# A change to a kernel

A Trainium2 kernel in raw Bass. Each change is traced through the code before it is run; then its result is given, and at the end why.

## The inputs

From the reference program:

~~~python
D_MODEL = 1024
BATCH = 1
SEQ = 512
DEPTH = 1
D_MIX = D_MODEL
M_HEADS = 4
M_HEAD_DIM = 128
D_MLSTM = M_HEADS * M_HEAD_DIM
D_GMLP = D_MIX - D_MLSTM
G_GROUPS = 4
G_DIM = D_GMLP // G_GROUPS
CHUNK = 128
CONV_K = 4
N_EXPERTS = 32
TOP_K = 4
D_FF = D_MODEL
SWIGLU_LIMIT = 7.0
SWIGLU_ALPHA = 1.702
MOE_BLOCK = 128
EPS = 1e-6
PROJ_SIZES = (D_MLSTM, D_MLSTM, D_MLSTM, D_MLSTM, M_HEADS, M_HEADS, D_GMLP, D_GMLP)
D_PROJ = sum(PROJ_SIZES)
kernel_name = "hybrid_mlstm_gmlp_moe"
_drawn_inputs = setup_inputs
def setup_inputs(seed: int = 0) -> dict:
    key = jax.random.key(seed)
    ks = jax.random.split(key, 24)
    nrm = lambda k, shape, s: jax.random.normal(k, shape, jnp.float32) * s
    L = DEPTH
    return {
        "x": nrm(ks[0], (BATCH, SEQ, D_MODEL), 1.0),
        "norm1_gain": 1.0 + nrm(ks[1], (L, D_MODEL), 0.05),
        "w_in": nrm(ks[2], (L, D_MODEL, D_PROJ), D_MODEL ** -0.5),
        "conv_qk": nrm(ks[3], (L, CONV_K, 2 * D_MLSTM), CONV_K ** -0.5),
        "b_igate": nrm(ks[4], (L, M_HEADS), 0.1),
        "b_fgate": jnp.linspace(3.0, 6.0, M_HEADS, dtype=jnp.float32)[None] + nrm(ks[5], (L, M_HEADS), 0.1),
        "mlstm_norm_gain": 1.0 + nrm(ks[6], (L, M_HEADS, M_HEAD_DIM), 0.05),
        "gmlp_ln_gain": 1.0 + nrm(ks[7], (L, D_GMLP), 0.05),
        "w_spatial": nrm(ks[8], (L, G_GROUPS, CHUNK, CHUNK), CHUNK ** -0.5),
        "b_spatial": 1.0 + nrm(ks[9], (L, G_GROUPS, CHUNK), 0.1),
        "gmlp_out_gain": 1.0 + nrm(ks[10], (L, D_GMLP), 0.05),
        "w_out": nrm(ks[11], (L, D_MIX, D_MODEL), D_MIX ** -0.5),
        "norm2_gain": 1.0 + nrm(ks[12], (L, D_MODEL), 0.05),
        "w_router": nrm(ks[13], (L, D_MODEL, N_EXPERTS), D_MODEL ** -0.5),
        "b_router": nrm(ks[14], (L, N_EXPERTS), 0.01),
        "w_up": nrm(ks[15], (L, N_EXPERTS, D_MODEL, 2 * D_FF), D_MODEL ** -0.5),
        "b_up": nrm(ks[16], (L, N_EXPERTS, 2 * D_FF), 0.02),
        "w_down": nrm(ks[17], (L, N_EXPERTS, D_FF, D_MODEL), D_FF ** -0.5),
        "b_down": nrm(ks[18], (L, N_EXPERTS, D_MODEL), 0.02),
        "final_gain": 1.0 + nrm(ks[19], (D_MODEL,), 0.05),
    }
def setup_inputs(seed=0):
    import zlib
    import numpy as np
    out = dict(_drawn_inputs(seed))
    spreads = {}
    factors = {'b_igate': 64.0, 'b_up': 6.246, 'b_down': 7.218}
    for name, (base, spread) in spreads.items():
        noise = np.random.default_rng([zlib.crc32(name.encode()), seed]).standard_normal(out[name].shape)
        drawn = base * np.exp(spread * noise) if base else spread * noise
        out[name] = __import__('jax').numpy.asarray(drawn.astype(out[name].dtype))
    for name, factor in factors.items():
        out[name] = (out[name] * factor).astype(out[name].dtype)
    return out
~~~

## The kernel

This version passes the check below. Parts that the changes do not touch are left out, as marked.

~~~python
import concourse.bass as bass
from concourse import mybir
from contextlib import ExitStack
f32 = mybir.dt.float32
f16 = mybir.dt.float16
i32 = mybir.dt.int32
u32 = mybir.dt.uint32
ALU = mybir.AluOpType
ACT = mybir.ActivationFunctionType
AXX = mybir.AxisListType.X
P = 128
T = 512
D = 1024
NT = T // P
NK = D // P
H = 4
HD = 128
DH = H * HD
NE = 32
TOPK = 4
BT = 32
NBMAX = T * TOPK // BT + NE
NROW = (T + BT) * H
YROW = (T * TOPK + BT) * H
QC = D // H
# ... lines 26 to 29 left out
def hybrid_layer(nc, x, norm1_gain, w_in, conv_qk, b_igate, b_fgate, mlstm_norm_gain, gmlp_ln_gain,
# ... lines 31 to 33 left out
    with ctx:
# ... lines 35 to 40 left out
        hres = nc.dram_tensor("hres", (NROW, QC), f32, kind="Internal").ap()
# ... lines 42 to 52 left out
        ident = sb("ident", [P, P])
# ... lines 54 to 57 left out
        base_tab = sb("base_tab", [P, NE + 4], i32)
        idx_g = sb("idx_g", [P, 1], u32)
# ... lines 60 to 66 left out
        xg, xT, ysb = m(QC), m(QC), m(QC)
# ... lines 68 to 88 left out
        R = W[1]
# ... lines 90 to 119 left out
        VG, VGG, QG, KG, UG, OG = range(6)
        wo = W[0][:, UPH:2 * UPH].rearrange("p (k n) -> p k n", k=NK)
        S = W[0][:, 2 * UPH:3 * UPH]
        xres = S[:, 0:4096].rearrange("p (c n) -> p c n", c=NT)
        hcat = S[:, 4096:8192].rearrange("p (c n) -> p c n", c=NT)
        vsqj = G[:, 2056:2568]
        sq1k = misc[:, 0:1024]
        wsp_src = ug[:, 0, :].rearrange("p (g s) -> p g s", g=H)
        rows_src = ug[0:60, 1, 0:P]
# ... lines 129 to 134 stand in the diff
            off[0] += n
            return W[0][:, off[0] - n:off[0]]
        yput = [tail(QC), tail(QC)]
        put = [tail(T), tail(T)]
        tok_row, tok_row_i = tail(T), tail(T).bitcast(i32)
        put_i, put_f = tail(2).bitcast(u32), tail(2)
        st_f = tail(4)
# ... lines 142 to 154 left out
        OH = r(512).rearrange("p (c k e) -> p c k e", c=NT, k=TOPK)
        tabs0 = off[0]
        OHD = r(512).rearrange("p (c k e) -> p c k e", c=NT, k=TOPK)
# ... lines 158 to 164 left out
        places = r(128).rearrange("p (c e) -> p c e", c=NT)
# ... lines 166 to 179 left out
        before, heavier, turnb, turn = r(36), r(32), r(32), r(4)
# ... lines 181 to 191 left out
        gain_q = R[:, 15896:16152]
        rk = R[:, 16152:16176]
        pick = [R[:, 16176:16304].rearrange("p (c t) -> p c t", c=NT), r(128).rearrange("p (c t) -> p c t", c=NT)]
# ... lines 195 to 198 left out
        B = [ctx.enter_context(nc.psum_tensor(f"B{i}", [P, 512], f32)) for i in range(8)]
        acc = [(B[1], B[2]), (B[3], B[4]), (B[6], B[7]), (B[0], B[5])]
        s_tile = sems("s_tile", NT)
        s_place, s_atp, s_order = sem("s_place"), sem("s_atp"), sem("s_order")
        s_gb, s_gtab, s_small_tab, s_spread, s_g32 = (sem("s_gb"), sem("s_gtab"), sem("s_small_tab"), sem("s_spread"),
                                                      sem("s_g32"))
        s_rows, s_wg, s_small, s_late = sem("s_rows"), sem("s_wg"), sem("s_small"), sem("s_late")
        s_grp = sems("s_grp", 6)
# ... lines 207 to 209 left out
        s_rT, s_vq = sem("s_rT"), sems("s_vq", 4)
# ... lines 211 to 226 left out
        s_trash = sem("s_trash")
        s_rc, s_v8, s_ex = sem("s_rc"), sem("s_v8"), sem("s_ex")
        s_mk, s_cnt, s_bb, s_ug, s_tabs, s_tab = (sem("s_mk"), sem("s_cnt"), sem("s_bb"), sem("s_ug"), sem("s_tabs"),
                                                  sem("s_tab"))
# ... lines 231 to 237 stand in the diff
        s_bz, s_buc, s_bdc = sem("s_bz"), sem("s_buc"), sem("s_bdc")
        m_xg, m_xT = sem("m_xg"), sem("m_xT")
        m_u = sems("m_u", 4)
        m_z, m_gl, m_sg, m_lc, m_t, m_act, m_aT = (sem(n) for n in ("m_z", "m_gl", "m_sg", "m_lc", "m_t", "m_act",
                                                                   "m_aT"))
        m_yh = sem("m_yh")
        m_y, m_yb, m_ys, m_sc, m_is, m_ig = sem("m_y"), sem("m_yb"), sem("m_ys"), sem("m_sc"), sem("m_is"), sem("m_ig")
        f_sq, f_out, f_sum = sem("f_sq"), sem("f_out"), sem("f_sum")
        f_y, f_r = sem("f_y"), sem("f_r")
        f_put, f_acc, f_placed = s_pick, s_out, s_tabs
# ... lines 248 to 252 left out
            def link(ins):
                n[0] += 1
                ins.then_inc(ch[name], 1)
                eng.wait_ge(ch[name], n[0])
# ... lines 257 to 262 left out
        def load_piece(eng, par, n, e):
            half_third = slice(PIECE * (n % 2), PIECE * (n % 2 + 1))
# ... lines 265 to 267 left out
        def load_bias_up(eng, par, e):
            src = b_up[0, e].rearrange("e (g j c) -> (e j) g c", j=H, c=QC)
            eng.dma_start(bias_up[par][0:P:BT, :].rearrange("p (g c) -> p g c", c=QC), src).then_inc(s_bu[par], 16)
# ... lines 271 to 275 left out
        def _(sp):
            def load_x(c):
                sp.dma_start(xin[:, c, :], x[0, P * c:P * (c + 1), :]).then_inc(s_tile[c], 16)
            def load_group(slot, c0):
                sp.dma_start(grp[slot], wcols(c0)).then_inc(s_grp[slot], 16)
            load_x(0)
            for n in range(4):
                sp.dma_start(grp[VG][:, 2 * n:2 * n + 2, :], wcols(1024)[:, 2 * n:2 * n + 2, :]).then_inc(s_vq[n], 16)
# ... lines 284 to 293 left out
            sp.dma_start(NM.rearrange("p h c t -> p (h c t)"),
                         nmrow.rearrange("(a h) t -> a (h t)", a=1).broadcast_to([P, H * T])).then_inc(s_nm, 16)
            sp.wait_ge(s_proj, 12)
            sp.dma_start(wo, w_out[0].rearrange("(k p) n -> p k n", p=P)).then_inc(s_wo, 16)
            sp.dma_start(yrow[0:T * TOPK * H, :].rearrange("(p r) (a n) -> p (r a) n", p=P, n=128),
                         yzero.unsqueeze(1).broadcast_to([P, T * TOPK * H * 2 // P, 128])).then_inc(s_yclear, 16)
            sp.wait_ge(s_p, NT * H)
            sp.dma_start(wr, w_router[0].rearrange("(k p) n -> p k n", p=P)).then_inc(s_n2row, 16)
            sp.dma_start(rb, b_router.broadcast_to([P, NE])).then_inc(s_n2row, 16)
            sp.wait_ge(s_proj, 24)
            for c in range(NT):
                sp.dma_start(xres[:, c, :], x[0, P * c:P * (c + 1), :]).then_inc(s_xres, 16)
# ... lines 306 to 311 left out
            for n in range(2):
                sp.dma_start(n2row[n], norm2_gain[:, 512 * n:512 * (n + 1)].broadcast_to([P, 512])).then_inc(s_n2row, 16)
            sp.wait_ge(s_bz, 1)
            for par in range(2):
                load_bias_up(sp, par, slice(par, par + 1))
                load_bias_dn(sp, par, slice(par, par + 1))
# ... lines 318 to 336 left out
            def next_expert(i, par, halves):
                e = bass.ts(sp.value_load(order_tab[0:1, bass.ts(2 * i + par, 1)], min_val=0, max_val=NE - 1), 1)
                done = sp.value_load(base_tab[0:1, bass.ts(2 * i + (par - 1), 1)], min_val=1, max_val=NBMAX - 1)
                for n in range(6):
                    if halves or n % 2 == 1:
                        sp.wait_ge((*m_u, m_yh, m_y)[n], done)
                        sp.nop(nofuse=True)
                    if n == 3:
                        sp.wait_ge(m_z, done)
                        sp.nop(nofuse=True)
# ... lines 347 to 351 left out
                sp.wait_ge(m_ys, done)
                sp.nop(nofuse=True)
# ... lines 354 to 356 left out
            with sp.Fori(2, NE // 2) as i:
                for par in range(2):
                    next_expert(i, par, False)
            done = sp.value_load(base_tab[0:1, NE - 1:NE], min_val=NE - 1, max_val=NBMAX - 2)
            written = sp.value_load(base_tab[0:1, NE + 2:NE + 3], min_val=NE - 2, max_val=NBMAX - 3)
            def places(c):
                rows = slice(P * H * TOPK * c, P * H * TOPK * (c + 1))
# ... lines 364 to 391 stand in the diff
            link = chained(pool, "pool")
            link(pool.memset(half[:], -0.5))
            link(pool.memset(ident[:], 0.0))
            pool.affine_select(out=ident[:], in_=ident[:], compare_op=ALU.not_equal, fill=1.0, base=0,
# ... lines 396 to 404 left out
            def rstd(col, n, done):
                link(pool.tensor_scalar(col, col, 1.0 / n, EPS, ALU.mult, ALU.add))
                pool.tensor_tensor(col, col, half[:, 0:col.shape[1]], ALU.pow).then_inc(done, 1)
            for c in range(NT):
                pool.wait_ge(s_xsq, c + 1)
                rstd(st[:, c:c + 1], D, s_xr)
# ... lines 411 to 429 left out
            pool.memset(misc[:, BIAS0:BIAS0 + 2 * (512 + QC)], 0.0).then_inc(s_bz, 1)
            pool.iota(iota_i, pattern=[[1, NBMAX]], base=0, channel_multiplier=0).then_inc(s_rc, 1)
            pool.iota(tokm_i, pattern=[[TOPK * P, NT], [1, TOPK]], base=-TOPK * T, channel_multiplier=TOPK)\
# ... lines 433 to 442 left out
            pool.dma_start(hsrow[T * H:NROW, :], zrow).then_inc(s_trash, 16)
            for c in range(NT):
                pool.wait_ge(s_h2, c + 1)
                rstd(st[:, 40 + c:41 + c], D, s_hr)
# ... lines 447 to 450 left out
            pool.memset(ysb, 0.0).then_inc(m_yb, 1)
            pool.wait_ge(s_tab, 2)
            total = pool.value_load(base_tab[0:1, NE:NE + 1], min_val=NE, max_val=NBMAX - 1)
            written = pool.value_load(base_tab[0:1, NE + 3:NE + 4], min_val=NE - 2, max_val=NBMAX - 3)
            def gather(g):
                pool.tensor_copy(idx_g[:], idx_tab[:, bass.ts(g, 1)]).then_inc(m_ig, 1)
# ... lines 457 to 463 stand in the diff
                pool.wait_ge(m_is, g + 1)
# ... lines 465 to 471 stand in the diff
            gather(3)
            pool.wait_ge(s_ytab, 1)
            pool.wait_ge(s_yclear, 16)
            scatter(0)
            with pool.Fori(4, written + 3) as g:
                pool.wait_ge(m_xT, g)
                pool.nop(nofuse=True)
                gather(g)
                pool.wait_ge(m_sc, 16 * (g - 3))
                pool.nop(nofuse=True)
                scatter(g - 3)
            pool.wait_ge(m_y, written + 1)
            pool.nop(nofuse=True)
            pool.iota(tok_row_i, pattern=[[1, T]], base=0, channel_multiplier=0).then_inc(s_rc, 1)
            with pool.If_lt(pool.to_reg(written + 2), pool.to_reg(total)):
                with pool.Fori(written + 3, total + 1) as g:
                    pool.wait_ge(m_xT, g)
                    pool.nop(nofuse=True)
                    gather(g)
                    pool.wait_ge(m_sc, 16 * (g - 3))
                    pool.nop(nofuse=True)
                    scatter(g - 2)
            for c in range(NT):
                pool.wait_ge(f_sq, c + 1)
                rstd(st_f[:, c:c + 1], D, f_r)
        @block.scalar
        def _(act):
            link = chained(act, "act")
            rows = rows_src
            for r0, n, src in ((0, 8, norm1_gain[0].rearrange("(k p) -> k p", p=P)), (8, 4, mlstm_norm_gain[0]),
# ... lines 502 to 504 left out
                act.dma_start(rows[r0:r0 + n, :], src).then_inc(s_rows if r0 == 0 else s_small, 16)
            for c in range(NT):
                act.wait_ge(s_tile[c], 16)
                act.activation(qkT[:, 2 * c:2 * c + 2, :], xin[:, c, :].rearrange("p (a n) -> p a n", a=2), ACT.Square,
                               accum_out=st[:, c:c + 1]).then_inc(s_xsq, 1)
            act.dma_start(bg[:, 0:4], b_igate.broadcast_to([P, H])).then_inc(s_gb, 16)
            act.dma_start(bg[:, 4:8], b_fgate.broadcast_to([P, H])).then_inc(s_gb, 16)
            act.dma_start(lng, gmlp_ln_gain.broadcast_to([P, DH])).then_inc(s_small, 16)
# ... lines 513 to 547 left out
            def squares_gating(c):
                act.wait_ge(s_hg, c + 1)
                after_squares()
                act.activation(vsqj, hcat[:, c, DH:D], ACT.Square, accum_out=st[:, 20 + c:21 + c]).then_inc(s_hsq, 1)
# ... lines 552 to 567 left out
            def squares_h(c):
# ... lines 569 to 571 left out
                act.activation(sq1k, xres[:, c, :], ACT.Square, accum_out=st[:, 40 + c:41 + c]).then_inc(s_h2, 1)
# ... lines 573 to 576 left out
                rows = slice(P * H * c, P * H * (c + 1))
                act.dma_start(hsrow[rows, :].rearrange("(p j) n -> p (j n)", j=H), HS[:, c % 2, :])\
                    .then_inc(s_rowst[c % 2], 16)
                act.dma_start(hres[rows, :].rearrange("(p j) n -> p (j n)", j=H), xres[:, c, :]).then_inc(s_hst, 16)
# ... lines 581 to 594 left out
                squares_h(c)
            act.wait_ge(s_v8, 1)
            act.activation(gate, gate, ACT.Exp).then_inc(s_ex, 1)
            act.wait_ge(s_ug, 1)
# ... lines 599 to 607 stand in the diff
                    .then_inc(f_sq, 1)
        @block.vector
        def _(dve):
            link = chained(dve, "dve")
# ... lines 612 to 616 left out
            for c in range(NT):
                for hf in range(2):
                    i = 2 * c + hf
                    dve.wait_ge(s_xT, i + 1)
                    V.tensor_tensor(xnT[:, 4 * hf:4 * hf + 4, P * c:P * (c + 1)],
                                    B[6 + hf][:].rearrange("p (k t) -> p k t", k=4),
                                    rowsT[:, 4 * hf:4 * hf + 4].unsqueeze(2).broadcast_to([P, 4, P]), ALU.mult)\
                        .then_inc(s_xTe, 1)
            V.tensor_reduce(fold4, ident[:].rearrange("p (a n) -> p n a", a=4)[:, 0:8, :], AXX, ALU.add)
# ... lines 626 to 646 left out
            def conv(f):
                dve.wait_ge(s_qev, f + 1)
                for j in range(4):
                    w = rowsT[:, 24 + 8 * j + f:25 + 8 * j + f]
                    if j == 0:
                        ins = V.tensor_scalar(qkT[:, f, :], qkpre[:, f, 0:T], w, None, ALU.mult)
# ... lines 653 to 770 left out
            def heads_norm(c):
# ... lines 772 to 779 left out
                V.tensor_tensor(hc, hc, neg.unsqueeze(2).broadcast_to([P, H, HD]), ALU.add).then_inc(s_xc, 1)
# ... lines 781 to 794 left out
            def residual(c, n):
# ... lines 796 to 798 left out
                s = slice(512 * n, 512 * (n + 1))
                V.tensor_tensor(xres[:, c, s], B[n][:], xres[:, c, s], ALU.add).then_inc(s_h, 1)
# ... lines 801 to 804 left out
            def second_gain(c, n):
# ... lines 806 to 811 left out
                V.tensor_tensor(by_group(HS[:, c % 2, :], n), by_row(xres[:, c, 512 * n:512 * (n + 1)]),
                                by_row(n2row[n]), ALU.mult).then_inc(s_hpre, 1)
            def norm_evac(c):
                for hf in range(2):
                    dve.wait_ge(s_nT, 2 * c + hf + 1)
                    V.tensor_tensor(hnT[:, c % 2, 4 * hf:4 * hf + 4, :], B[4 + hf][:].rearrange("p (k t) -> p k t", k=4),
                                    n2g[:, 4 * hf:4 * hf + 4].unsqueeze(2).broadcast_to([P, 4, P]), ALU.mult)\
                        .then_inc(s_nTe, 1)
            def top_experts(c):
# ... lines 821 to 831 left out
                link(V.tensor_copy(idxf[:, c, :], i8[:, c, 0:TOPK]))
                link(V.tensor_tensor(OH[:, c], iota_f[:, 0:NE].unsqueeze(1).broadcast_to([P, TOPK, NE]),
                                     idxf[:, c, :].unsqueeze(2).broadcast_to([P, TOPK, NE]), ALU.is_equal))
# ... lines 835 to 838 left out
            def one_hots(to, place, tiles):
                n = tiles.stop - tiles.start
                link(V.tensor_tensor(to, lanes.unsqueeze(1).broadcast_to([P, n, BT]),
# ... lines 842 to 847 stand in the diff
                one_hots(pick[0][:, 0:3, :], rk[:, 0:3], slice(0, 3))
            def heads(c):
                numerators(c)
# ... lines 851 to 861 left out
            def routing_constants():
# ... lines 863 to 869 left out
                link(V.tensor_scalar(partf[:, 3:4], partf[:, 1:2], float(T * TOPK * H), None, ALU.add))
# ... lines 871 to 875 left out
                link(V.tensor_reduce(fold32, ident[:].rearrange("p (a n) -> p n a", a=4), AXX, ALU.add))
                V.tensor_copy(spread16, fold32.unsqueeze(1).broadcast_to([P, H, BT]))
                V.tensor_copy(spread, fold32.unsqueeze(1).broadcast_to([P, H, BT]))
            for c in range(NT):
# ... lines 880 to 887 left out
                if c == 1:
                    second_gain(0, 0)
                    second_gain(0, 1)
                    for j in range(H):
                        q = slice(BT * j, BT * (j + 1))
                        for n in range(2):
                            V.tensor_copy(gain_q[q, P * n:P * (n + 1)].rearrange("p (r i) -> p r i", r=4),
# ... lines 895 to 909 left out
            V.tensor_tensor(gate, v8[:, :, 0:TOPK], v8[:, :, 0:1].broadcast_to([P, NT, TOPK]), ALU.subtract)\
# ... lines 911 to 913 left out
            V.tensor_scalar(pick[0][:, 3, :], lanes, rk[:, 3:4], st[:, 43:44], ALU.is_equal, ALU.mult).then_inc(s_pick, 1)
            V.tensor_scalar(rk[:, 16:17], B[1][:, 96:97], BT + 0.5, None, ALU.is_gt)
            link(V.tensor_scalar(cnt_i[0:NE, 1:2], B[1][0:NE, 64:65], float(BT - 1), None, ALU.add))
            link(V.tensor_scalar(cnt_i[0:NE, 2:3], cnt_i[0:NE, 1:2], 5, None, ALU.logical_shift_right))
            link(V.tensor_scalar(cnt[0:NE, 4:5], cnt_i[0:NE, 2:3], 1.0, None, ALU.max))
            link(V.tensor_scalar(late[0:NE, 0:1], cnt[0:NE, 4:5], float(NE), late[0:NE, 1:2], ALU.mult, ALU.add))
# ... lines 920 to 926 stand in the diff
            dve.wait_ge(s_rank, 2)
            rank = B[5][0:NE, 64:65]
            V.tensor_scalar(turn[0:NE, 0:1], rank, 2.0, -1.0, ALU.mult, ALU.add)
# ... lines 930 to 940 left out
            one_hots(pick[1], rk[:, 12:16], slice(0, NT))
            dve.wait_ge(s_bb, 1)
            link(V.tensor_scalar(bbs[:, 0:NE], B[1][:, 0:NE], float(BT), None, ALU.mult))
            link(V.tensor_tensor(places, ranks, bbs[:, 0:NE].unsqueeze(1).broadcast_to([P, NT, NE]), ALU.add))
            link(V.tensor_tensor(OHD, OH, places.unsqueeze(2).broadcast_to([P, NT, TOPK, NE]), ALU.mult))
# ... lines 946 to 952 left out
            slots = iota16[:, 0:BT].unsqueeze(1).broadcast_to([P, 16, BT])
            blocks = iota16.unsqueeze(1).broadcast_to([P, 16, NBMAX])
            lo_b, hi_b = lo16.unsqueeze(2).broadcast_to([P, 16, BT]), hi16.unsqueeze(2).broadcast_to([P, 16, NBMAX])
            V.tensor_tensor(G16, blocks, hi_b, ALU.is_equal).then_inc(s_ug, 1)
            link(V.tensor_tensor(U16, slots, lo_b, ALU.is_equal))
            V.tensor_tensor(UT16, U16, tokm.unsqueeze(2).broadcast_to([P, NT * TOPK, BT]), ALU.mult).then_inc(s_ug, 1)
# ... lines 959 to 963 left out
            link(V.tensor_reduce(gsum, gate, AXX, ALU.add))
            link(V.reciprocal(grec, gsum))
            link(V.tensor_tensor(gate, gate, grec.unsqueeze(2).broadcast_to([P, NT, TOPK]), ALU.mult))
# ... lines 967 to 984 stand in the diff
            V.tensor_copy(gate_s, B[1][:, 0:NBMAX]).then_inc(s_small_tab, 1)
            dve.wait_ge(s_spread, 1)
            V.tensor_scalar(rowf, B[4][:, 0:NBMAX], 0.0, partf[:, 2:3], ALU.is_equal, ALU.mult)
            link(V.tensor_scalar(tok_i, B[4][:, 0:NBMAX], float(T * TOPK), None, ALU.add))
# ... lines 989 to 991 left out
            V.scalar_tensor_tensor(idx_y, B[4][:, 0:NBMAX], float(H), rowf, ALU.mult, ALU.add).then_inc(s_ytab, 1)
            dve.wait_ge(s_spread, 2)
            V.tensor_copy(gate_tab[:, 1:NBMAX + 1], B[6][:, 0:NBMAX]).then_inc(s_gtab, 1)
# ... lines 995 to 1013 left out
            def block_out(g, par, to=ysb, copied=None):
                dve.wait_ge(m_y, g)
                if to is ysb:
                    dve.wait_ge(m_is, g if copied is None else copied)
                V.tensor_tensor(to, B[5][:, 0:QC], bias_dn[par], ALU.add).then_inc(m_yb, 1)
                dve.wait_ge(m_yb, g + 1)
                V.tensor_scalar(to, to, gate_tab[:, bass.ts(g, 1)], None, ALU.mult).then_inc(m_ys, 1)
            def places_of(n, g):
                link(V.tensor_scalar(put_i[:, n:n + 1], idx_tab[:, bass.ts(g, 1)], 2, None, ALU.logical_shift_right))
                link(V.tensor_copy(put_f[:, n:n + 1], put_i[:, n:n + 1]))
                V.tensor_scalar(put[n], tok_row, put_f[:, n:n + 1], None, ALU.is_equal).then_inc(f_put, 1)
            def act_turn(g, lead):
                if lead:
                    dve.wait_ge(m_y, g)
                dve.wait_ge(m_act, g + 1)
                V.transpose(aT, z[:, 0:256]).then_inc(m_aT, 1)
            def x_turn(g):
                dve.wait_ge(m_xg, 16 * (g - 1))
                V.transpose(xT, xg).then_inc(m_xT, 1)
            def expert(par, i, first, last, out_first=False):
                lead = not isinstance(first, int)
                if lead:
                    dve.wait_ge(s_bu[par], 16 * i + 16)
                    dve.nop(nofuse=True)
                    V.stream_shuffle(bias_up[par], bias_up[par], [0] * BT).then_inc(s_buc, 1)
                    dve.wait_ge(s_buc, 2 * i + (par + 1))
                    dve.nop(nofuse=True)
                if out_first:
                    block_out(first, 1 - par, to=yput[0])
# ... lines 1043 to 1051 left out
                dve.nop(nofuse=True)
                V.stream_shuffle(bias_dn[par], bias_dn[par], [0] * BT).then_inc(s_bdc, 1)
                dve.wait_ge(s_bdc, 2 * i + (par + 1))
                dve.nop(nofuse=True)
                with dve.If_lt(dve.to_reg(first + 1), dve.to_reg(last)):
                    with dve.Fori(first + 1, last) as g:
# ... lines 1058 to 1060 left out
            def base(e):
                return dve.value_load(base_tab[0:1, bass.ts(e, 1)], min_val=1, max_val=NBMAX - 1)
            expert(0, 0, 0, base(1))
            expert(1, 0, base(1), base(2))
            with dve.Fori(1, NE // 2 - 1) as i:
# ... lines 1066 to 1069 left out
            total = dve.value_load(base_tab[0:1, NE:NE + 1], min_val=NE, max_val=NBMAX - 1)
            def sums(c):
                dve.wait_ge(f_rows[c], 32)
                ins = V.tensor_tensor(yfin[:, c, 0:D], yfin[:, c, 0:D], yfin[:, c, D:2 * D], ALU.add)
                if c < 2:
                    link(ins)
                    ins = V.tensor_tensor(yfin[:, c, 0:D], yfin[:, c, 0:D], yfin[:, c, 2 * D:3 * D], ALU.add)
                link(ins)
            def add_rest(c):
                dve.wait_ge(f_acc, ACC0 + c + 1)
                for hf in range(2):
                    s = slice(512 * hf, 512 * (hf + 1))
# ... lines 1082 to 1087 stand in the diff
            block_out(total, 1, to=yput[1])
            sums(0)
            sums(1)
            add_rest(0)
            dve.wait_ge(s_late, 16)
# ... lines 1093 to 1102 left out
        def _(pe):
            mm = nc.tensor.matmul
            def project(n, lhs, rhs, slot):
                pe.wait_ge(s_grp[slot], 16)
# ... lines 1107 to 1112 left out
                for k in range(NK):
                    ins = mm(B[n % 2][:], lhs(k), rhs(k), start=(k == 0), stop=(k == NK - 1))
# ... lines 1115 to 1118 left out
            for _ in range(5):
                mm(B[4][:, 0:P], ident[:], ident[:], start=True, stop=True)
            pe.wait_ge(s_rows, 16)
            nc.tensor.transpose(B[5][:, 0:8], rows_src[0:8, :], ident[0:8, 0:8]).then_inc(s_rT, 1)
            def turn_x(c):
                pe.wait_ge(s_tile[c], 16)
                for hf in range(2):
                    if c >= 1:
                        pe.wait_ge(s_xTe, 2 * c + hf - 1)
                    for k in range(4):
                        ins = nc.tensor.transpose(B[6 + hf][:, P * k:P * (k + 1)],
                                                  xin[:, c, P * (4 * hf + k):P * (4 * hf + k + 1)], ident[:])
                    ins.then_inc(s_xT, 1)
            turn_x(0)
            for c in range(NT):
                if c >= 2:
                    pe.wait_ge(s_pev, c - 1)
                for k in range(NK):
                    if k % 4 == 0:
                        pe.wait_ge(s_xTe, 2 * c + k // 4 + 1)
                    if c == 0 and k % 2 == 0:
                        pe.wait_ge(s_vq[k // 2], 16)
# ... lines 1141 to 1150 left out
            nc.tensor.transpose(B[3][:, 0:60], rows_src, ident[0:60, 0:60]).then_inc(s_rT, 1)
# ... lines 1152 to 1155 left out
            for f in range(8):
# ... lines 1157 to 1163 left out
                if f == 1:
                    pe.wait_ge(s_lf, 1)
                    pe.wait_ge(s_const, 5)
                    mm(B[5][:, 0:16], tri, lf, start=True, stop=True).then_inc(s_btok, 1)
# ... lines 1168 to 1261 left out
            def router_turn(c):
                if c >= 1:
                    pe.wait_ge(s_nTe, 2 * c)
                for hf in range(2):
                    pe.wait_ge(s_h, 2 * c + hf + 1)
                    for k in range(4):
                        ins = nc.tensor.transpose(B[4 + hf][:, P * k:P * (k + 1)],
                                                  xres[:, c, P * (4 * hf + k):P * (4 * hf + k + 1)], ident[:])
                    ins.then_inc(s_nT, 1)
            def router_strips(c):
                if c == 0:
                    pe.wait_ge(s_n2row, 64)
                for k in range(NK):
# ... lines 1275 to 1277 left out
                    ins = mm(B[6][BT * a:BT * (a + 1), 0:P], wr[:, k, :], hnT[:, c % 2, k, :], start=(k < 4), stop=(k >= 4))
                ins.then_inc(s_strip, 1)
            def router_fold(c):
# ... lines 1281 to 1285 left out
                mm(B[7][:, 0:NE], strips, fold32, start=True, stop=True).then_inc(s_lg, 1)
# ... lines 1287 to 1307 left out
                project_out(c)
            router_turn(NT - 1)
            router_strips(NT - 1)
# ... lines 1311 to 1320 stand in the diff
                for _ in range(n):
                    mm(B[4][:, 0:128], ident[:], wr[:, 0:4, :], start=True, stop=True)
            pe.wait_ge(s_pick, 1)
# ... lines 1324 to 1327 left out
            for c in range(NT):
                mm(B[1][0:NE, 64:65], Mk16[:, c, :], ones16[:, 0:1], start=(c == 0), stop=(c == NT - 1))
            for c in range(NT):
                ins = mm(B[1][:, 96:97], ones16, Mk16[:, c, 0:1], start=(c == 0), stop=(c == NT - 1))
            ins.then_inc(s_cnt, 1)
            def late_rows():
                pe.wait_ge(s_ranked, 1)
                mm(B[5][0:NE, 0:NE], nbb[0:NE, P:P + NE], ident[0:NE, 0:NE], start=True, stop=True).then_inc(s_rank, 1)
            def place_ranks():
                pe.wait_ge(s_ranked, 2)
                mm(B[5][0:NE, 64:65], heavier[0:NE, 0:NE], ones[0:NE, 0:1], start=True, stop=True).then_inc(s_rank, 1)
            def place_turns():
                pe.wait_ge(s_ranked, 3)
                mm(B[5][0:NE, 128:128 + NE], turnb[0:NE, 0:NE], ident[0:NE, 0:NE], start=True, stop=True)\
                    .then_inc(s_rank, 1)
            def bases():
                pe.wait_ge(s_ranked, 4)
                mm(B[1][:, 0:NE], nbb[0:NE, 0:P], before[0:NE, 0:NE], start=True, stop=True).then_inc(s_bb, 1)
                mm(B[6][0:NE, 0:1], before[0:NE, 0:NE], ones[0:NE, 0:1], start=True, stop=True).then_inc(s_place, 1)
            def order():
                pe.wait_ge(s_atp, 1)
                mm(B[7][:, 0:NE + 1], nbb[0:NE, 0:P], behind[0:NE, 0:NE + 1], start=True, stop=True)
                mm(B[7][:, 64:64 + NE], expb[0:NE, :], atp[0:NE, 0:NE], start=True, stop=True).then_inc(s_order, 1)
            def table(U, G, bank):
                for a in range(NT * TOPK):
                    s = a % 4
                    ins = mm(B[bank][BT * s:BT * (s + 1), 0:NBMAX], U[:, a, :], G[:, a, :], start=(a < 4), stop=(a >= 12))
                ins.then_inc(s_tabs, 1)
            def spread_table(n, sp, small, bank):
                pe.wait_ge(s_small_tab, n)
                mm(B[bank][:, 0:NBMAX], sp.rearrange("p j t -> p (j t)"), small, start=True, stop=True)\
                    .then_inc(s_spread, 1)
            def between(k):
# ... lines 1361 to 1364 left out
                elif k == 4:
                    pe.wait_ge(s_pick, 3)
                    pick_rows(1, range(NT)).then_inc(s_picked, 1)
            busy(3)
            pe.wait_ge(s_pick, 2)
# ... lines 1370 to 1374 left out
            def in_halves(loaded):
                return isinstance(loaded, int) and loaded in (16, 32)
            def block_up(g, par, before, loaded):
# ... lines 1378 to 1380 left out
                for k in range(NK):
                    if loaded is not None and k % (2 if in_halves(loaded) else 4) == 0:
                        pe.wait_ge(s_w[par][k // 2], loaded)
                        pe.nop(nofuse=True)
                    for j in range(H):
                        ins = mm(B[0][BT * j:BT * (j + 1), :].rearrange("p (g n) -> p g n", g=2),
                                 xT[:, BT * k:BT * (k + 1)], up(par)[:, k, :, QC * j:QC * (j + 1)],
# ... lines 1388 to 1392 left out
            def block_down(g, par, loaded):
                pe.wait_ge(m_aT, g)
                pe.wait_ge(m_yb, g)
                for q in range(NK):
                    if loaded is not None and q % (4 if in_halves(loaded) else 8) == 0:
                        pe.wait_ge(s_w[par][4 + q // 4], loaded)
                        pe.nop(nofuse=True)
                    for j in range(H):
                        ins = mm(B[5][BT * j:BT * (j + 1), 0:QC], aT[:, BT * q:BT * (q + 1)],
                                 down(par)[:, q, QC * j:QC * (j + 1)], start=(q == 0), stop=(q == NK - 1))
                    if q % 4 == 3:
                        ins.then_inc(m_yh if q == 3 else m_y, 1)
            def put_rows(n, tiles, done):
                for early in (0, 1):
                    for c in tiles:
                        for j in (early, early + 2):
                            q = slice(BT * j, BT * (j + 1))
                            ins = mm(acc[c][j // 2][:, QC * (j % 2):QC * (j % 2 + 1)], put[n][q, P * c:P * (c + 1)],
                                     yput[n][q, :], start=(n == 0 and early == 0), stop=False)
                    ins.then_inc(f_placed, 1)
                    pe.wait_ge(f_placed, PLACED0 + done + early + 1)
            def add_tile(c, rows, stop):
                for hf in range(2):
                    ins = mm(acc[c][hf][:], ident[:], rows[:, 512 * hf:512 * (hf + 1)], start=False, stop=stop)
                return ins
            def add_residual(c):
# ... lines 1419 to 1425 stand in the diff
                if out_first:
                    block_down(first, 1 - par, 16 * i + 16 * par)
                block_up(first, par, lead, 16 * i + 16)
                if out_first:
                    pe.wait_ge(m_ys, first)
# ... lines 1431 to 1438 stand in the diff
                    tables()
                    last = base(1)
                with pe.If_lt(pe.to_reg(first + 1), pe.to_reg(last)):
                    with pe.Fori(first + 1, last) as g:
                        block_up(g, par, True, None)
                        block_down(g, par, 16 * i + 16)
            def base(e):
                return pe.value_load(base_tab[0:1, bass.ts(e, 1)], min_val=1, max_val=NBMAX - 1)
            def tables():
                pe.wait_ge(s_ug, 2)
                table(UT16, G16, 5)
                order()
# ... lines 1451 to 1461 left out
            with pe.Fori(2, NE // 2 - 1) as i:
# ... lines 1463 to 1466 left out
            total = pe.value_load(base_tab[0:1, NE:NE + 1], min_val=NE, max_val=NBMAX - 1)
            block_down(total, 1, 16 * (NE // 2))
            pe.wait_ge(m_ys, total)
            pe.nop(nofuse=True)
            pe.wait_ge(m_z, total)
# ... lines 1472 to 1482 stand in the diff
                add_place(c, 3, True).then_inc(f_acc, 1)
_INS = ["x", "norm1_gain", "w_in", "conv_qk", "b_igate", "b_fgate", "mlstm_norm_gain", "gmlp_ln_gain",
        "w_spatial", "b_spatial", "gmlp_out_gain", "w_out", "norm2_gain", "w_router", "b_router",
        "w_up", "b_up", "w_down", "b_down", "final_gain"]
_OUTS = [((1, T, D), "float32")]
# ... lines 1488 to 1504 left out
~~~

## The check

Each version is built for the chip and then run in the instruction-level simulator with its race detector on. The run must end, and the outputs must be finite and agree with the reference within bounds. A version can fail by a data race, a semaphore race, a deadlock, NaN or inf, wrong values, a read of memory that it has not written, or a refusal by the build. The simulator fills memory that was never written with NaN and refuses most reads of bytes that still belong to an earlier tile.

## Change 1, to the kernel above

~~~diff
--- before.py
+++ after.py
@@ -129,6 +129,7 @@
         rspread = ug[:, 2, :]
         yfin = W[0][:, 0:16384].rearrange("p (c n) -> p c n", c=NT)
         hfin = W[0][:, 16384:20480].rearrange("p (c n) -> p c n", c=NT)
+        scaled = yfin[:, NT - 1, 2 * D:3 * D]
         grow = W[0][:, 20480:21504]
         off[0] = 21504
         def tail(n):
@@ -231,7 +232,7 @@
         s_w = [sems(f"s_w{par}_", 6) for par in range(2)]
         s_ranked, s_rank = sem("s_ranked"), sem("s_rank")
         s_yclear = sem("s_yclear")
-        f_rows, f_rest = s_vq, s_grp[QG]
+        f_rows, f_rest, f_last = s_vq, s_grp[QG], s_grp[KG]
         s_n2row, s_ytab = sem("s_n2row"), sem("s_ytab")
         s_hpre, s_hst, s_pick, s_picked = sem("s_hpre"), sem("s_hst"), sem("s_pick"), sem("s_picked")
         s_bu, s_bd = sems("s_bu", 2), sems("s_bd", 2)
@@ -364,28 +365,19 @@
                 return yrow[rows, :].rearrange("(p r) n -> p (r n)", r=H * TOPK)
             def load_rows(c):
                 sp.dma_start(yfin[:, c, :], places(c)).then_inc(f_rows[c], 16)
-            def load_residual(c):
-                rows = slice(P * H * c, P * H * (c + 1))
-                sp.dma_start(hfin[:, c, :], hres[rows, :].rearrange("(p j) n -> p (j n)", j=H)).then_inc(s_tile[c], 16)
             sp.wait_ge(m_u[3], done)
             sp.nop(nofuse=True)
             sp.wait_ge(m_sc, 16 * written)
             sp.nop(nofuse=True)
-            load_rows(0)
-            sp.wait_ge(m_y, done)
-            sp.nop(nofuse=True)
-            load_residual(0)
-            load_residual(1)
-            load_rows(1)
-            load_residual(2)
-            load_residual(3)
-            sp.dma_start(grow, final_gain.rearrange("(a n) -> a n", a=1).broadcast_to([P, D])).then_inc(s_late, 16)
-            load_rows(2)
-            sp.dma_start(yfin[:, 3, 0:3 * D], places(3)[:, 0:3 * D]).then_inc(f_rows[3], 16)
-            sp.dma_start(yfin[:, 3, 3 * D:4 * D], places(3)[:, 3 * D:4 * D]).then_inc(f_rest, 16)
+            for c in range(NT - 1):
+                load_rows(c)
+            sp.dma_start(yfin[:, 3, 0:2 * D], places(3)[:, 0:2 * D]).then_inc(f_rows[3], 16)
+            sp.dma_start(yfin[:, 3, 2 * D:3 * D], places(3)[:, 2 * D:3 * D]).then_inc(f_rest, 16)
+            sp.dma_start(yfin[:, 3, 3 * D:4 * D], places(3)[:, 3 * D:4 * D]).then_inc(f_last, 16)
             for c in range(NT):
                 sp.wait_ge(f_y, c + 1)
-                sp.dma_start(out[0, P * c:P * (c + 1), :], yfin[:, c, 0:D]).then_inc(f_out, 16)
+                sp.dma_start(out[0, P * c:P * (c + 1), :], yfin[:, c, 0:D] if c < NT - 1 else scaled)\
+                    .then_inc(f_out, 16)
             sp.wait_ge(f_out, 16 * NT)
         @block.gpsimd
         def _(pool):
@@ -457,7 +449,8 @@
                 pool.wait_ge(m_ig, g - 1)
                 pool.nop(nofuse=True)
                 pool.indirect_dma_start(out=xg, out_offset=None, in_=hsrow,
-                                        in_offset=bass.IndirectOffsetOnAxis(ap=idx_g[:, 0:1], axis=0))\
+                                        in_offset=bass.IndirectOffsetOnAxis(ap=idx_g[:, 0:1], axis=0),
+                                        bounds_check=T * H - 1, oob_is_err=False)\
                     .then_inc(m_xg, 16)
             def scatter(g):
                 pool.tensor_copy(idx_s[:], idx_y[:, bass.ts(g, 1)]).then_inc(m_is, 1)
@@ -465,7 +458,8 @@
                 pool.wait_ge(m_ys, g + 1)
                 pool.nop(nofuse=True)
                 pool.indirect_dma_start(out=yrow, out_offset=bass.IndirectOffsetOnAxis(ap=idx_s[:, 0:1], axis=0),
-                                        in_=ysb, in_offset=None).then_inc(m_sc, 16)
+                                        in_=ysb, in_offset=None, bounds_check=T * TOPK * H - 1, oob_is_err=False)\
+                    .then_inc(m_sc, 16)
             pool.wait_ge(m_xT, 2)
             gather(2)
             pool.wait_ge(m_xT, 3)
@@ -599,9 +593,20 @@
             act.activation(G32, G16, ACT.Copy).then_inc(s_g32, 1)
             act.wait_ge(s_tab, 1)
             total = act.value_load(base_tab[0:1, NE:NE + 1], min_val=NE, max_val=NBMAX - 1)
-            with act.Fori(0, total) as g:
+            done = act.value_load(base_tab[0:1, NE - 1:NE], min_val=NE - 1, max_val=NBMAX - 2)
+            def swish(g):
                 act.wait_ge(m_gl, g + 1)
                 act.activation(sg, z[:, 0:256], ACT.Sigmoid, scale=ALPHA).then_inc(m_sg, 1)
+            with act.Fori(0, done) as g:
+                swish(g)
+            act.wait_ge(m_y, done)
+            act.nop(nofuse=True)
+            for c in range(NT):
+                rows = slice(P * H * c, P * H * (c + 1))
+                act.dma_start(hfin[:, c, :], hres[rows, :].rearrange("(p j) n -> p (j n)", j=H)).then_inc(s_tile[c], 16)
+            act.dma_start(grow, final_gain.rearrange("(a n) -> a n", a=1).broadcast_to([P, D])).then_inc(s_late, 16)
+            with act.Fori(done, total) as g:
+                swish(g)
             for c in range(NT):
                 act.wait_ge(f_sum, c + 1)
                 act.activation(yfin[:, c, D:2 * D], yfin[:, c, 0:D], ACT.Square, accum_out=st_f[:, c:c + 1])\
@@ -842,6 +847,10 @@
                                      place.unsqueeze(2).broadcast_to([P, n, BT]), ALU.is_equal))
                 V.tensor_tensor(to, to, st[:, 40 + tiles.start:40 + tiles.stop].unsqueeze(2).broadcast_to([P, n, BT]),
                                 ALU.mult).then_inc(s_pick, 1)
+            def picked_rows(n):
+                to, of, gain = (a.rearrange(f"p (m {order}) -> p m r i", m=2, r=4)
+                                for a, order in ((xg, "r i"), (B[3][:, QC * n:QC * (n + 1)], "i r"), (gain_q, "r i")))
+                return V.tensor_tensor(to, of, gain, ALU.mult)
             def picks_early():
                 dve.wait_ge(s_cnt, 1)
                 link(V.scalar_tensor_tensor(rk[:, 0:3], ranks[:, 0:3, 0], 1.0, Mk[:, 0:3, 0], ALU.add, ALU.mult))
@@ -920,7 +929,7 @@
             V.tensor_scalar(nbb[0:NE, P:P + NE], ones[0:NE, 0:NE], late[0:NE, 0:1], None, ALU.mult).then_inc(s_ranked, 1)
             link(V.tensor_scalar(nbb[0:NE, 0:P], ones[0:NE, :], cnt[0:NE, 4:5], None, ALU.mult))
             dve.wait_ge(s_picked, 1)
-            link(V.tensor_tensor(xg, B[3][:, 0:QC], gain_q, ALU.mult))
+            link(picked_rows(0))
             V.transpose(xT, xg).then_inc(m_xT, 1)
             dve.wait_ge(s_rank, 1)
             V.tensor_scalar(heavier[0:NE, 0:NE], B[5][0:NE, 0:NE], late[0:NE, 0:1], None, ALU.is_lt).then_inc(s_ranked, 1)
@@ -967,18 +976,18 @@
             V.tensor_tensor(Ug.rearrange("p (c k) t -> p c k t", c=NT), U16.rearrange("p (c k) t -> p c k t", c=NT),
                             gate.unsqueeze(3).broadcast_to([P, NT, TOPK, BT]), ALU.mult).then_inc(s_ug, 1)
             dve.wait_ge(s_picked, 2)
-            V.tensor_tensor(xg, B[3][:, QC:2 * QC], gain_q, ALU.mult).then_inc(s_pick, 1)
+            picked_rows(1).then_inc(s_pick, 1)
             dve.wait_ge(s_pick, 4)
             dve.wait_ge(m_u[3], 1)
             V.transpose(xT, xg).then_inc(m_xT, 1)
             V.tensor_tensor(z, B[0][:], bias_up[0], ALU.add).then_inc(m_z, 1)
+            V.tensor_scalar(base_tab[:, NE + 3:NE + 4], B[7][:, NE - 1:NE], -1.0, None, ALU.add)
             dve.wait_ge(s_tabs, 1)
             V.tensor_copy(tok_s, B[5][:, 0:NBMAX]).then_inc(s_small_tab, 1)
             dve.wait_ge(s_order, 1)
             V.tensor_copy(base_tab[:, 0:NE + 1], B[7][:, 0:NE + 1])
             V.tensor_scalar(base_tab[:, NE + 1:NE + 2], B[7][:, NE:NE + 1], -1.0, None, ALU.add)
             V.tensor_scalar(base_tab[:, NE + 2:NE + 3], B[7][:, NE:NE + 1], -2.0, None, ALU.add)
-            V.tensor_scalar(base_tab[:, NE + 3:NE + 4], B[7][:, NE - 1:NE], -1.0, None, ALU.add)
             V.tensor_copy(order_tab[:], B[7][:, 64:64 + NE]).then_inc(s_tab, 1)
             dve.wait_ge(s_tab, 1)
             dve.wait_ge(s_tabs, 2)
@@ -1082,6 +1091,12 @@
                     ins = V.tensor_tensor(yfin[:, c, s], yfin[:, c, s], acc[c][hf][:], ALU.add)
                 ins.then_inc(f_sum, 1)
             def final_norm(c):
+                if c == NT - 1:
+                    dve.wait_ge(f_sum, NT)
+                    link(V.tensor_tensor(scaled, yfin[:, c, 0:D], grow, ALU.mult))
+                    dve.wait_ge(f_r, c + 1)
+                    V.tensor_scalar(scaled, scaled, st_f[:, c:c + 1], None, ALU.mult).then_inc(f_y, 1)
+                    return
                 dve.wait_ge(f_r, c + 1)
                 V.scalar_tensor_tensor(yfin[:, c, 0:D], yfin[:, c, 0:D], st_f[:, c:c + 1], grow, ALU.mult, ALU.mult)\
                     .then_inc(f_y, 1)
@@ -1311,10 +1326,10 @@
             router_fold(NT - 1)
             def pick_rows(n, tiles):
                 for c in tiles:
-                    quarters = xres[:, c, :].rearrange("p (m j i r) -> p j m r i", m=2, j=H, r=4)
+                    quarters = xres[:, c, :].rearrange("p (m j n) -> p j m n", m=2, j=H)
                     for j in range(H):
                         ins = mm(B[3][BT * j:BT * (j + 1), QC * n:QC * (n + 1)]
-                                 .rearrange("p (m r i) -> p m r i", m=2, r=4), pick[n][:, c, :], quarters[:, j],
+                                 .rearrange("p (m n) -> p m n", m=2), pick[n][:, c, :], quarters[:, j],
                                  start=(c == 0), stop=(c == NT - 1))
                 return ins
             def busy(n):
@@ -1419,7 +1434,8 @@
                 pe.wait_ge(s_tile[c], 32)
                 add_tile(c, hfin[:, c, :], False)
             def add_place(c, k, stop):
-                pe.wait_ge(f_rest if (c, k) == (3, 3) else f_rows[c], 32)
+                loaded = {(3, 2): f_rest, (3, 3): f_last}
+                pe.wait_ge(loaded.get((c, k), f_rows[c]), 32)
                 return add_tile(c, yfin[:, c, D * k:D * (k + 1)], stop)
             def expert(par, i, first, last, out_first=False):
                 lead = not isinstance(first, int)
@@ -1431,8 +1447,8 @@
                     pe.nop(nofuse=True)
                     pe.wait_ge(f_put, PUT0 + 2)
                     put_rows(0, range(NT - 1), 0)
-                    for _ in range(16):
-                        mm(B[5][:, QC:QC + P], ident[:], ident[:], start=True, stop=True)
+                    for c in range(NT - 1):
+                        add_residual(c)
                 if lead and not out_first:
                     block_down(first, 1 - par, 16 * i + 16 * par)
                 if not lead:
@@ -1472,11 +1488,8 @@
             pe.nop(nofuse=True)
             put_rows(0, range(NT - 1, NT), 2)
             put_rows(1, range(NT), 4)
-            add_residual(0)
-            add_residual(1)
             for c in range(2):
                 add_place(c, 3, True).then_inc(f_acc, 1)
-            add_residual(2)
             add_residual(3)
             for c in (2, 3):
                 add_place(c, 2, False)
~~~

### Trace

1. The diff, hunk by hunk.
- `scaled` names `yfin[:, 3, 2048:3072]`.
- `f_last` aliases `s_grp[KG]`.
- SP tail: the `hfin` and `grow` loads leave SP; tile 3's rows load as 0:2D, 2D:3D and 3D:4D; tile 3's output comes from `scaled`.
- Gather and scatter gain `bounds_check` with `oob_is_err=False`.
- ACT: the sigmoid loop splits at `done`; the `hfin` and `grow` loads sit between.
- DVE: new `picked_rows`, used for `xg` twice (B3, `gain_q`).
- DVE: the write of `base_tab[:, NE + 3]`, which reads B7 column 31, moves up.
- `final_norm(3)` works in two steps through `scaled`.
- PE: `pick_rows` reads contiguous quarters.
- PE: `add_place` picks its semaphore; `add_residual(0..2)` moves into the last expert in place of 16 dummy matmuls on B5.

2. `scaled`: who else uses `yfin[:, 3, 2D:3D]`? SP's DMA fills it (`f_rest`), and PE reads it in `add_place(3, 2)`. DVE overwrites it only after `dve.wait_ge(f_sum, NT)`. The fourth `f_sum` comes from `add_rest(3)`, which waits `f_acc` at ACC0 + 4, and PE raises that after `add_place(3, 3, True)`, later in its program than `add_place(3, 2)`. The Trainium skill's TensorE page says matmuls complete in program order, so the read is over. ACT's square writes D:2D of tile 3, not 2D:3D. The first multiply is linked before the second reads it, and SP stores after `f_y` reaches 4. This closes.

3. `f_last`: `add_place` waits for 32. `s_grp[slot]` gains 16 from `load_group`, and the tail DMA adds another 16. The actual `load_group(KG, ...)` call is in an omitted line; one load per slot is what `f_rest` on QG also implies. `sums(3)` needs only 0:2D, as `c < 2` alone adds a third slice, and `f_rows[3]` covers those.

4. SP tail: may all rows load before `m_y` reaches `done`? `wo` at UPH:2·UPH and `S` of 8192 columns give UPH = 8192, so `yfin` at 0:16384 is the up-weight part and `hfin` starts the down part. `m_u[3]` at `done` ends the up reads of W[0]. The scatter count: the pool loops scatter blocks 0..done−2, then done..total−2, which is total−2 in all; SP's `written` is total−2 from column NE + 2. The wait `16 * written` therefore covers every scatter, provided the tables hold the right numbers.

5. ACT loads: can `act.wait_ge(m_y, done)` block itself? Block done−1 needs its sigmoid, issued in `Fori(0, done)`, and its down projection is `block_down(first, ...)` with first = done, before `block_up(first)` on PE. Nothing there needs `swish(done)`. The `hfin` and `grow` columns are then free of down-weight reads. The earlier wait on `s_hst` is in an omitted line, so the order of `hres` store against load cannot be read here. No cycle is visible.

6. PE residuals: `put_rows(0, range(3), 0)` starts B1–B4, B6, B7 with its `early == 0` matmuls; the other half-banks are then overwritten with bits clear. `add_residual(0..2)` with `start=False` adds on top. It waits `s_tile[c]` at 32, which ACT supplies after `m_y` = done, already met by the preceding `block_down(first)`. Tile 3 keeps its residual at the end, after its own `put_rows`. Each residual is added once. The removed B5 dummies carried no increment.

7. Bounds: a real gather index reaches 511·4+3 = 2047 = T·H−1, and a real scatter index 2047·4+3 = 8191 = T·TOPK·H−1. Rows above are padding and are skipped. Are skipped `xg` rows unwritten? `picked_rows` fills all 128 partitions of `xg` twice before the first gather, so stale rows are finite, and the dropped scatter keeps them out of `yrow`. The code for padding indices is partly omitted.

8. Pick layout: `quarters` now is (m j n), n = 128, so B3 holds (m, i, r). `picked_rows` reads B3 as "m i r" viewed m r i, with `xg` and `gain_q` as "m r i". `gain_q` was written "(r i)" in each half. The result equals the old order, with one PSUM input on VectorE. This closes.

9. The moved write. DVE now runs, in order: `dve.wait_ge(m_u[3], 1)`; the `xT` transpose; the `z` addition; `V.tensor_scalar(base_tab[:, NE + 3:NE + 4], B[7][:, NE - 1:NE], -1.0, ...)`; and only then `dve.wait_ge(s_tabs, 1)` and `dve.wait_ge(s_order, 1)`. Who writes B7 column 31? `order()`: `mm(B[7][:, 0:NE + 1], nbb..., behind...)`, whose completion is signalled by the next matmul's `.then_inc(s_order, 1)`.

10. Could an earlier wait already cover `order()`? On PE the first expert runs `block_up(first, ...)`, which raises `m_u[3]`, and afterwards `if not lead: tables()`. `tables()` waits `s_ug` at 2, does 16 matmuls into B5 (raising `s_tabs`), then `order()`. So `m_u[3]` at 1 precedes the B7 write. `s_pick` at 4 is DVE's own, and `s_picked` belongs to the pick matmuls. Nothing DVE has waited on implies `order()`.

11. Could the reverse order hold, with PE waiting for this DVE read? `order()` waits `s_atp` at 1, and `tables()` waits `s_ug` at 2, whose increment precedes `picked_rows(1)` in DVE's program. The moved instruction has no increment at all, and the `z` addition's `m_z` is not waited for in `tables()` as printed. The line that increments `s_atp` is omitted; it likely comes before the moved instruction in DVE's program, and then it does not cover that read. So PE's write of B7 and DVE's read are unordered in both directions.

12. The effect: column 31 still holds an older result, such as `router_fold`'s `mm(B[7][:, 0:NE], strips, ...)`, or is being written in the same cycles. The PSUM page of the Trainium skill calls a TensorE write against a VectorE read of one bank and quadrant a collision. A stale read would also spoil pool's `written`, read from `base_tab[0:1, NE + 3:NE + 4]` after `s_tab`, but that comes later than the unordered pair.

13. Weighing: the residual move, `scaled`, the bounds and the pick layout hold on the printed lines. The read of B7 ahead of `s_order` is unordered against `order()` on every schedule, since no semaphore links them. It is met at the routing tables, before any later wrong loop count. The expected first failure is a data race on PSUM bank 7 between TensorE's `order()` matmul and VectorE's moved `tensor_scalar`.

Verdict before the run: it fails with a data race (chance of passing: 4 in 100).

### Result

The version failed with a data race.

~~~text
PsumBankConflict: PSUM bank conflict (core 0): DVE READ(B7) and the earlier PE WRITE(B7) both use PSUM bank 7, partitions 0-31, and nothing orders them: the earlier instruction is PE instruction #627 and engine DVE is only synchronized with PE instructions through #609.
Prior Instruction I-3157 :  PE Matmult out=[dt.float32@B7_set+64:[[512, 128], [1, 32]]] in=[dt.float32@W1_set+12804:[[24576, 32], [1, 32]], dt.float32@W1_set+12532:[[24576, 32], [1, 128]]] start_tensor_calc=True stop_tensor_calc=True tile_size=(32, 128) tile_position=(0, 0)  update:S[s_order]++1
Current Instruction I-1658 : DVE TensorScalarPtr out=[dt.int32@base_tab_set+35:[[36, 128], [1, 1]]] in=[dt.float32@B7_set+31:[[512, 128], [1, 1]], -1] op0=AluOpType.add reverse0=False op1=AluOpType.bypass reverse1=False apply_transpose=False is_tensor_scalar_addr=False is_scalar_tensor_tensor=False is_tensor_tensor_scan=False negate_second_output=False 
~~~

## Trying a fix

Steps 9 to 11 found this fault. The message pairs DVE's read of B7 column 31 into `base_tab` column 35 with the matmul at B7+64 that raises `s_order`; DVE is synchronized only through PE #609, the matmul is #627. The read has to follow `dve.wait_ge(s_order, 1)`.

~~~diff
--- before.py
+++ after.py
@@ -982,5 +982,4 @@
             V.transpose(xT, xg).then_inc(m_xT, 1)
             V.tensor_tensor(z, B[0][:], bias_up[0], ALU.add).then_inc(m_z, 1)
-            V.tensor_scalar(base_tab[:, NE + 3:NE + 4], B[7][:, NE - 1:NE], -1.0, None, ALU.add)
             dve.wait_ge(s_tabs, 1)
             V.tensor_copy(tok_s, B[5][:, 0:NBMAX]).then_inc(s_small_tab, 1)
@@ -989,4 +988,5 @@
             V.tensor_scalar(base_tab[:, NE + 1:NE + 2], B[7][:, NE:NE + 1], -1.0, None, ALU.add)
             V.tensor_scalar(base_tab[:, NE + 2:NE + 3], B[7][:, NE:NE + 1], -2.0, None, ALU.add)
+            V.tensor_scalar(base_tab[:, NE + 3:NE + 4], B[7][:, NE - 1:NE], -1.0, None, ALU.add)
             V.tensor_copy(order_tab[:], B[7][:, 64:64 + NE]).then_inc(s_tab, 1)
             dve.wait_ge(s_tab, 1)
~~~

With the read back behind `s_order`, both matmuls of `order()` precede it, and `s_tab` is still raised after it by `order_tab`, so the readers of column NE + 3 stay ordered. No count changes. The risk is a second fault hidden so far in the tail: the loads issued by ACT, `f_last`, the earlier residual sums or the bounds checks. The trace found those parts sound, though some lines are left out. Chance of passing: 85 in 100.

The patched version passed the check.

The pass confirms that the read of B7 column 31 is ordered once it follows `dve.wait_ge(s_order, 1)`; the patched version was not run on a chip. The patch cures the fault and adds no wait. It gives up only the early placement of this one read. The other printed reads of B7 into `base_tab` and `order_tab` already follow that wait. The kept hunks passed together; none was tested alone.

## Why change 1 failed

The deciding rule is that two engines may use one PSUM bank and quadrant only with an order between them, whichever columns they touch. It comes from the message and the Trainium skill's PSUM page. Before the change, `dve.wait_ge(s_order, 1)` stood ahead of this read.

A chip could be harmed, depending on when the read falls. The PSUM page says that an overlap is not arbitrated and raises error 1004 with mostly wrong reader data. A read ahead of `order()` would also give the pool a stale `written` (not run).

The trace in hindsight. The trace's verdict was right. Step 9 decided it: it set the moved read ahead of `s_order` and named `order()` as writer of the bank. Step 10 holds as well: `m_u[3]` at 1 comes before that write.

Step 11 leaned on the omitted line that raises `s_atp`; the message's "nothing orders them" settles that doubt. Step 12's older content of column 31 is a guess, and its two cases leave out a read that comes after the write, which is the order in which the message names the two. Steps 3, 5 and 7 rest partly on left-out lines for the KG load, the `s_hst` wait and the padding indices. The patched version keeps all of those hunks and passed, so the check raised nothing against them on this input.

To carry over. When a PSUM access is moved across a semaphore wait, check that each access of another engine to that bank and quadrant, other columns included, is still ordered before it or after it. For a read, the write whose value it needs must come before it.
